# A change to a kernel

A Trainium2 kernel in raw Bass. Each change is traced through the code before it is run; then its result is given, and at the end why.

## The inputs

From the reference program:

~~~python
D_MODEL = 1024
BATCH = 1
SEQ = 512
DEPTH = 2
N_HEADS = 16
N_KV_HEADS = 2
HEAD_DIM = 64
GROUP = N_HEADS // N_KV_HEADS
ROT_DIM = HEAD_DIM // 4
ROPE_THETA = 500000.0
WINDOW = 128
BLOCK = 128
CONV_CH = D_MODEL // 2
CONV_WIDTH = 31
D_FF = -(-(8 * D_MODEL) // (3 * 256)) * 256
EPS = 1e-6
Q_W = N_HEADS * HEAD_DIM
KV_W = N_KV_HEADS * HEAD_DIM
IN_W = Q_W + 2 * KV_W + 2 * CONV_CH + 2 * D_MODEL
SPLITS = tuple(int(s) for s in np.cumsum([Q_W, KV_W, KV_W, CONV_CH, CONV_CH, D_MODEL])[:])
DEPTH_2 = 1
CHUNK = 128
RET_HEADS = 4
RET_DK = 128
RET_DV = 256
RET_QK_W = RET_HEADS * RET_DK
RET_V_W = RET_HEADS * RET_DV
SGU_GROUPS = 4
SGU_W = 1024
SGU_GW = SGU_W // SGU_GROUPS
D_FF_2 = 2816
CONV_W = 3
ROPE_BASE = 10000.0
IN_SPLITS = (RET_QK_W, RET_QK_W, RET_V_W, RET_V_W, SGU_W, SGU_W, D_MODEL, D_MODEL)
IN_W_2 = sum(IN_SPLITS)
_drawn_inputs = setup_inputs
def setup_inputs(seed=0):
    out = dict(first_inputs(seed))
    for name, value in second_inputs(seed + 1).items():
        if name != "x":
            out[name + "_2"] = value
    return out
def setup_inputs(seed=0):
    import zlib
    import numpy as np
    out = dict(_drawn_inputs(seed))
    spreads = {}
    factors = {'norm_mix': 3.009,
     'q_norm': 8.0,
     'k_norm': 8.0,
     'sinks': 18.089,
     'conv_ln_g': 3.41,
     'conv_ln_b': 3.681,
     'sgu_ln_b_2': 20.338,
     'b_spatial_2': 19.359,
     'conv_b_2': 4.06,
     'sgu_ln_g_2': 5.611,
     'g_post_mix_2': 3.79,
     'g_pre_ffn_2': 3.029,
     'g_post_ffn_2': 4.334}
    for name, (base, spread) in spreads.items():
        noise = np.random.default_rng([zlib.crc32(name.encode()), seed]).standard_normal(out[name].shape)
        drawn = base * np.exp(spread * noise) if base else spread * noise
        out[name] = __import__('jax').numpy.asarray(drawn.astype(out[name].dtype))
    for name, factor in factors.items():
        out[name] = (out[name] * factor).astype(out[name].dtype)
    return out
~~~

## The kernel

This version passes the check below. Parts that the changes do not touch are left out, as marked.

~~~python
from contextlib import ExitStack, contextmanager
import concourse.bass as bass
from concourse import mybir
import numpy as np
ALU = mybir.AluOpType
ACT = mybir.ActivationFunctionType
F32 = mybir.dt.float32
F32R = mybir.dt.float32r
P = 128
D = 1024
T = 512
KT = D // P
# ... lines 13 to 20 left out
FT = FF // P
# ... lines 22 to 26 left out
CH = 2048
# ... lines 28 to 42 left out
KEPT = 12
# ... lines 44 to 47 left out
N_CHUNKS = DEPTH * L_CHUNKS + S_CHUNKS
# ... lines 49 to 59 left out
    def count(self, sem):
        if sem.name not in self.counts:
            self.counts[sem.name] = Count(self.eng, sem)
        return self.counts[sem.name]
# ... lines 64 to 82 left out
        self.eng, self.sem, self.base, self.n = eng, sem, 0, 0
    def up(self, by=1):
        self.n += by
        return by
    def skip(self, by=1):
        self.n += by
    def next(self, by=1):
        self.n += by
        return self.base + self.n
    def now(self, back=0):
        return self.base + (self.n - back)
def program(nc, W, X, CONST, PARL, PARS, ROPE1, ROPE2, SGT, DIST, GOUT, OUT, strides):
    with ExitStack() as ctx:
# ... lines 96 to 103 left out
        raw = sb("w_raw", [P, 2, CH])
# ... lines 105 to 112 left out
        rstd = sb("rstd", [P, T])
# ... lines 114 to 116 left out
        tA = sb("tA", [P, T + 2])
        tB = sb("tB", [P, T + 2])
        tC = sb("tC", [P, T])
# ... lines 120 to 135 left out
        _, _, w3 = phase(("act_hi__", [P, FT, T], F32), ("act__", [P, FT - 2, T], F32), ("w_third_sum", [P, 2, CH // 4], F32))
# ... lines 137 to 180 left out
        def sem(name):
            return ctx.enter_context(nc.semaphore(name))
        s_x0 = sem("first_tile_loaded")
        s_xk = [sem("second_tile_loaded"), sem("third_tile_loaded"), sem("fourth_tile_loaded"),
                sem("two_tiles_loaded"), sem("x_loaded")]
        s_more = sem("first_more_loaded")
        s_rest = sem("first_rest_loaded")
        s_cst = sem("constants_loaded")
        s_par = sem("params_loaded")
# ... lines 190 to 195 stand in the diff
        s_half = sem("half_done")
        s_mmf = sem("tile_taken")
        s_ms = sem("misc_ready")
        s_msf = sem("misc_taken")
        s_fn = sem("scalar_value")
        s_val = sem("vector_value")
# ... lines 202 to 234 left out
        s_ao = sem("scalar_own")
        s_do = sem("vector_own")
# ... lines 237 to 252 left out
        s_so = sem("weight_operand_ready")
        s_ds = sem("weight_sum_by_vector")
# ... lines 255 to 257 left out
        s_sm = sem("strassen_product_ready")
        s_sc = sem("product_copied")
        s_sv = sem("product_taken")
# ... lines 261 to 287 left out
        OP = CH // 4
        A12, A22, A21, A11 = (slice(i * OP, (i + 1) * OP) for i in range(4))
# ... lines 290 to 315 left out
        def _(e):
            L = Loops(e, "sp", strides)
            w_free, raw_q, k_in, k_turned = (L.count(s) for s in (s_w, s_qr, s_kr, s_kt))
            operands = L.count(s_so)
            def load_free(n, slot, read, cols=CH):
                e.wait_ge(s_so, read)
                e.dma_start(raw[:, slot, 0:cols],
                            W[bass.ds(n, 1), :, 0:cols].rearrange("a p c -> (a p) c")).then_inc(s_raw[slot], 16)
# ... lines 324 to 326 left out
            def swap_halves(dst, src, told):
                for to, at in ((slice(0, DK // 2), slice(DK // 2, DK)), (slice(DK // 2, DK), slice(0, DK // 2))):
                    e.dma_start(dst[to, :], src[at, :]).then_inc(told, 16)
            def load(n, slot, cols=CH):
                e.wait_ge(s_w, w_free.next())
                e.dma_start(raw[:, slot, 0:cols],
                            W[bass.ds(n, 1), :, 0:cols].rearrange("a p c -> (a p) c")).then_inc(s_raw[slot], 16)
# ... lines 334 to 337 left out
            def first_weights(cs, landed):
                e.dma_start(raw[:, 0, cs], W[0:1, :, cs].rearrange("a p c -> (a p) c")).then_inc(landed, 16)
            def x_tiles(a, b, landed):
                e.dma_start(x[:, a:b, :], X[a:b].rearrange("k p t -> p k t")).then_inc(landed, 16)
# ... lines 342 to 347 left out
            first_weights(slice(CH // 2, CH), s_rest)
# ... lines 349 to 351 left out
            with L.loop(0, DEPTH) as l:
# ... lines 353 to 355 left out
                e.dma_start(parl[:], PARL[bass.ds(l, 1)].rearrange("a p c -> (a p) c")).then_inc(s_par, 16)
# ... lines 357 to 371 left out
                for c in range(QT):
                    e.wait_ge(s_qr, raw_q.next())
                    swap_pairs(swapped1, ssum[:])
                    load(n + (9 + c), (c + 1) % 2)
                load(n + (9 + QT), 1)
# ... lines 377 to 390 stand in the diff
                        pair_weights(n + (gate_up + 4) + i * 2 + c, c, operands.now(-1), operands.now(-3))
                        operands.skip(5)
                load_free(n + (L_CHUNKS - L_DOWN), 0, operands.now(-1), HALF)
                operands.skip(5)
                load_free(n + (L_CHUNKS - L_DOWN + 1), 1, operands.now(-1), HALF)
                operands.skip(2)
# ... lines 397 to 417 left out
            for hd in range(RH):
                for i, (to, src, told) in enumerate(((rqx, tA, s_sw), (ssum, tB, s_sk))):
                    e.wait_ge(s_mmf, DEPTH * L_MM + 8 + 8 + 8 + 16 + 2 + 4 * hd + i + 1)
                    swap_halves(to[:], src[:, 0:T], told)
# ... lines 422 to 431 left out
            for j in range(2 * TB):
                b, cs = j // 2, slice(j % 2 * T, j % 2 * T + T)
                e.wait_ge(s_fin, j + 1)
                e.dma_start(OUT[:, b, cs], zr[:, b, cs]).then_inc(s_out, 16)
            e.wait_ge(s_out, 16 * 2 * TB)
        @block.gpsimd
        def _(e):
            L = Loops(e, "pool", strides)
            sq_in, added, zeroed = L.count(s_sq), L.count(s_sum), L.count(s_zs)
            zero, own = L.count(s_zero), L.count(s_po)
# ... lines 442 to 452 stand in the diff
                e.dma_start(w3[:, a, :], W[n:n + 1, :, A11].rearrange("a p c -> (a p) c"),
                            accum_op=ALU.add).then_inc(s_a3[a], 16)
            def add_squares():
                e.wait_ge(s_zs, zeroed.next())
                for k in range(KT - 1):
# ... lines 458 to 463 left out
            def q_scale():
# ... lines 465 to 473 left out
                e.tensor_tensor(r, r, t, ALU.mult).then_inc(s_qn, scale.up())
            e.memset(tD[:], 0.0).then_inc(s_po, own.up())
            e.memset(tC[:, 0:P], 1.0).then_inc(s_po, own.up())
            e.memset(tC[:, P:2 * P], 0.0).then_inc(s_po, own.up())
            e.wait_ge(s_po, own.now())
            for kv, r in enumerate(kv_rows):
                e.memset(tC[r, P + kv * HD:P + kv * HD + HD], 1.0).then_inc(s_po, own.up())
# ... lines 481 to 483 left out
            for l in range(0, DEPTH):
# ... lines 485 to 489 left out
                for r in raws:
# ... lines 491 to 495 left out
                for r in raws:
                    r.skip(16 * (L_DOWN // 2))
                add_squares()
        @block.scalar
        def _(e):
# ... lines 501 to 506 stand in the diff
            root, gel, par, r2 = L.count(s_rs), L.count(s_gel), L.count(s_par), L.count(s_r2)
            high, sums = L.count(s_sh), L.count(s_ds)
            done, copies = L.count(s_sm), L.count(s_sc)
            thirds = [L.count(s_a3[0]), L.count(s_a3[1])]
            firsts = [L.count(s_a1[0]), L.count(s_a1[1])]
# ... lines 512 to 516 left out
            misc_taken.skip(1)
            def prep(slot, cols=CH, after_half=False):
                e.wait_ge(s_raw[slot], raws[slot].next(16))
# ... lines 520 to 523 left out
                e.activation(whi[:, slot, 0:cols], raw[:, slot, 0:cols], ACT.Copy).then_inc(s_whi, whi_out.up())
            def prep_out(c):
                e.wait_ge(s_raw[c % 2], raws[c % 2].next(16))
                e.wait_ge(s_mm, tiles.now())
                e.activation(wo[:, c, 0, :], raw[:, c % 2, :], ACT.Copy).then_inc(s_whi, whi_out.up())
            def prep_part(cs):
                e.activation(whi[:, 0, cs], raw[:, 0, cs], ACT.Copy).then_inc(s_whi, whi_out.up())
            def prep_rest():
                prep_part(slice(CH // 2, CH))
            def inverse_root(src, dst, signal=None):
                e.activation(src, src, ACT.Ln).then_inc(s_ao, own.up())
                e.wait_ge(s_ao, own.now())
                told = signal or fn
                e.activation(dst, src, ACT.Exp, scale=-0.5).then_inc(told.sem, told.up())
            def hi(dst, src, scale=1.0):
                e.activation(dst, src, ACT.Copy, scale=scale).then_inc(s_fn, fn.up())
# ... lines 540 to 544 left out
            def head_root():
                e.wait_ge(s_msf, misc_taken.next())
                e.activation(ks, kt, ACT.Ln).then_inc(s_ao, own.up())
                e.wait_ge(s_ao, own.now())
                e.activation(kr, ks, ACT.Exp, scale=-0.5).then_inc(s_ao, own.up())
                e.wait_ge(s_ao, own.now())
                e.activation(ks, kr, ACT.Square).then_inc(s_r2, r2.up())
            def up_gate(slot, cols=CH):
                tiles.skip(2)
                prep(slot, cols)
                e.wait_ge(s_mmf, taken.next(2))
                e.activation(tC[:], tB[:, 0:T], ACT.Sigmoid).then_inc(s_fn, fn.up())
            def exps(s, h):
                e.wait_ge(s_m, mxs.next())
                head = 2 * s + h
                hs = slice(4 * h, 4 * h + 4)
                e.activation(es[:, hs], ng[:, hs], ACT.Exp, bias=parl[:, A_SINK + head:A_SINK + head + 1])
                for n in range(TB):
# ... lines 563 to 565 left out
                    last = e.activation(p, p, ACT.Exp, bias=ng[:, j:j + 1], accum_out=ls[:, j:j + 1])
# ... lines 567 to 576 left out
            def raw_query():
                e.wait_ge(s_mm, tiles.next())
                e.activation(sq[:, 0, :], mm[0][:], ACT.Square).then_inc(s_sqq, sqq.up())
                e.activation(ssum[:], mm[0][:], ACT.Copy, scale=parl[:, A_QN:A_QN + 1]).then_inc(s_qr, raw_q.up())
            def scale_guess():
                e.wait_ge(s_hm, means.next())
                e.activation(qs[:, 1, :], qs[:, 0, :], ACT.Ln).then_inc(s_ao, own.up())
                e.wait_ge(s_ao, own.now())
                e.activation(qs[:, 1, :], qs[:, 1, :], ACT.Exp, scale=-0.5).then_inc(s_qx, guess.up())
# ... lines 586 to 592 left out
            for cs, told in ((slice(0, CH // 4), s_raw[0]), (slice(CH // 4, CH // 2), s_more)):
                e.dma_start(raw[:, 0, cs], W[0:1, :, cs].rearrange("a p c -> (a p) c")).then_inc(told, 16)
            e.preload_act_table_set(LN_EXP)
            e.wait_ge(s_po, 5)
            e.activation(onr[:, :, :], tC[:, 0:2 * P].rearrange("p (a b) -> p a b", a=2), ACT.Copy).then_inc(s_one, 1)
# ... lines 598 to 620 left out
            for l in range(0, DEPTH):
                e.preload_act_table_set(LN_EXP)
                e.wait_ge(s_msf, misc_taken.next())
                e.activation(rstd[:], ems, ACT.Ln).then_inc(s_ao, own.up())
                e.wait_ge(s_ao, own.now())
                e.activation(rstd[:], rstd[:], ACT.Exp, scale=-0.5).then_inc(s_fn, fn.up())
# ... lines 627 to 631 left out
                e.activation(sq[:, 1, :], pr[:, 0, 0:2, :].rearrange("p a b -> p (a b)"),
                             ACT.Square).then_inc(s_ao, own.up())
                e.wait_ge(s_ao, own.now())
# ... lines 635 to 690 left out
                misc_taken.skip(1)
                for t, dst in enumerate((tA[:, 0:T], tC[:], tD[:], sq[:, 0, :])):
# ... lines 693 to 696 left out
                e.wait_ge(s_msf, misc_taken.next())
                inverse_root(tB[:, 0:T], rstd_c)
                for t in range(CT):
                    e.wait_ge(s_val, val.next())
                    silu = e.activation(y[:, t, :], y[:, t, :], ACT.Silu, scale=parl[:, A_LG + t:A_LG + t + 1],
# ... lines 702 to 704 left out
                    else:
                        silu.then_inc(s_ao, own.up())
                        e.wait_ge(s_ao, own.now())
# ... lines 708 to 719 left out
                        prep(m // 4)
                def high_of(n, src):
                    e.activation(spot(whi, n), src, ACT.Copy).then_inc(s_sh, high.up())
                def copied_out(dst, src, product):
                    e.wait_ge(s_sm, done.now(-product))
# ... lines 725 to 730 stand in the diff
                    e.wait_ge(s_ds, sums.next())
                    e.activation(first_and_second_sum(whi), raw[:, p % 2, 2 * OP:CH], ACT.Copy).then_inc(s_sh, high.up())
                def other_highs(p):
                    e.activation(twelve_and_twenty_two(whi, p),
                                 raw[:, p % 2, 0:2 * OP].rearrange("p (b c) -> p b c", b=2),
                                 ACT.Copy).then_inc(s_sh, high.up())
                def third_high(p):
                    e.wait_ge(s_a3[p % 2], thirds[p % 2].next(16))
                    high_of(4, w3[:, p % 2, :])
# ... lines 740 to 742 left out
                def squared(m, d):
                    e.wait_ge(s_sum, added.next())
                    square(x[:, m, :], d)
                e.preload_act_table_set(LN_EXP)
                e.wait_ge(s_val, val.next())
                for k in range(HK):
# ... lines 749 to 754 left out
                    squared(k, 0)
# ... lines 756 to 760 left out
                    else:
                        landed(0)
                        e.wait_ge(s_mm, tiles.now())
                        high_of(0, raw[:, 0, A11])
# ... lines 765 to 771 left out
                    squared(HK + k, 1)
                    if k == 2:
                        e.wait_ge(s_ds, sums.next())
                        high_of(1, raw[:, 0, A21])
                        high_of(2, tA[:, 0:T])
                        high_of(3, raw[:, 0, A12])
# ... lines 778 to 780 left out
                high_of(6, raw[:, 0, A22])
# ... lines 782 to 787 left out
                e.wait_ge(s_ds, sums.next())
                high_of(5, tC[:])
                copied_out(copy_2[0], bank_x[0], 3)
                token_high(B22, k, x[:, KT - 1, second_half], g)
                copied_out(copy_5[0], bank_z[0], 2)
# ... lines 793 to 827 stand in the diff
                    e.wait_ge(s_val, val.next())
                    hi(tile(acth, m), tile(actf, m))
                def silu():
                    e.wait_ge(s_val, val.next())
                    e.activation(tC[:], tA[:, 0:T], ACT.Silu).then_inc(s_fn, fn.up())
                def gated_pair(p, m, split):
                    last = p == FT - 1
                    e.wait_ge(s_ds, sums.next())
                    e.wait_ge(s_sm, done.now(1))
                    high_of(5, raw[:, p % 2, A12])
# ... lines 838 to 844 stand in the diff
                    copied_out(copy_5[p % 2], bank_z[p % 2], 1)
                    copied_out(copy_2[p % 2], bank_x[p % 2], 3)
                    if not last:
# ... lines 848 to 853 stand in the diff
                        act_high(m)
                for p in range(2, FT):
                    gated_pair(p, p - 1, p > KEPT)
                def prep_down(slot, product):
                    landed(slot)
                    e.wait_ge(s_sm, done.now(-product))
                    e.activation(whi[:, slot, 0:HALF], raw[:, slot, 0:HALF], ACT.Copy).then_inc(s_whi, whi_out.up())
# ... lines 861 to 863 left out
                e.wait_ge(s_sm, done.now(-4))
# ... lines 865 to 870 left out
                done.skip(7)
# ... lines 872 to 892 left out
            for i in range(2):
                prep(0, after_half=True)
                if i == 0:
                    e.wait_ge(s_msf, misc_taken.next())
                    inverse_root(tD[:], rstd[:], signal=root)
# ... lines 898 to 906 left out
            inverse_root(mv[:, :, 1:2], mv[:, :, 1:2])
# ... lines 908 to 927 left out
            e.activation(sm[:, 1, :], sm[:, 0, :], ACT.Exp, scale=-1.0).then_inc(s_fn, fn.up())
# ... lines 929 to 933 left out
            def decay_table(hd):
                e.wait_ge(s_val, val.next())
                e.activation(dtab[:, hd, :], dtab[:, hd, :], ACT.Exp).then_inc(s_fn, fn.up())
# ... lines 937 to 945 left out
            def head_squares():
                for d in range(2):
                    e.wait_ge(s_val, val.next())
                    e.activation(sq[:, d, :], (tC, tD)[d][:], ACT.Square).then_inc(s_fn, fn.up())
                e.wait_ge(s_val, val.next())
                hi(sumh[:], sq[:, 0, :])
            def output_root():
                e.preload_act_table_set(LN_EXP)
                e.wait_ge(s_msf, misc_taken.next())
# ... lines 955 to 1025 left out
            def root_half(hs):
                e.wait_ge(s_msf, misc_taken.next())
# ... lines 1028 to 1055 left out
            e.wait_ge(s_msf, misc_taken.next())
# ... lines 1057 to 1060 left out
            def gelu():
                taken.skip(2)
                e.wait_ge(s_val, val.next())
                e.activation(tC[:], tC[:], ACT.Gelu_apprx_tanh).then_inc(s_fn, fn.up())
# ... lines 1065 to 1097 left out
        def _(e):
            L = Loops(e, "dve", strides)
            whi_in, w_out, tiles, taken = L.count(s_whi), L.count(s_w), L.count(s_mm), L.count(s_mmf)
            misc, misc_taken, fn, val = L.count(s_ms), L.count(s_msf), L.count(s_fn), L.count(s_val)
# ... lines 1102 to 1105 left out
            raw_q, sums, means, scale, dens = (L.count(s) for s in (s_qr, s_hs, s_hm, s_qn, s_rl))
# ... lines 1107 to 1109 left out
            highs, operands, wsums = L.count(s_sh), L.count(s_so), L.count(s_ds)
            done, copies, products = L.count(s_sm), L.count(s_sc), L.count(s_sv)
# ... lines 1112 to 1115 left out
            e.sem_inc(s_sv, 8)
# ... lines 1117 to 1119 left out
            e.sem_inc(s_msf, 1)
# ... lines 1121 to 1137 left out
            def take(dst, bank, op_in=None):
                e.wait_ge(s_mm, tiles.next())
                TT(dst, four[bank], rstd[:] if op_in is None else op_in, ALU.mult).then_inc(s_mmf, taken.up())
# ... lines 1141 to 1148 left out
            def lo(dst, src, hi_, out=None):
                e.wait_ge(s_fn, fn.next())
                told = out or sub
# ... lines 1152 to 1212 left out
            for l in range(0, DEPTH):
# ... lines 1214 to 1249 left out
                def newton():
                    e.wait_ge(s_r2, r2.next())
                    e.wait_ge(s_msf, misc_taken.now())
# ... lines 1253 to 1278 left out
                TS(kt, kt, 1.0 / HD, None, ALU.mult).then_inc(s_msf, misc_taken.up())
# ... lines 1280 to 1304 left out
                for c in range(QT):
# ... lines 1306 to 1323 left out
                    e.wait_ge(s_hs, sums.next())
# ... lines 1325 to 1329 left out
                    TT(tC[:], swapped1, rope1[:, 1, :], ALU.mult).then_inc(s_do, own.up())
                    e.wait_ge(s_mmf, taken.now())
                    e.wait_ge(s_do, own.now())
                    TT(qr[:, c % 2, :], tB[:, 0:T], tC[:], ALU.add).then_inc(s_q, qo.up())
# ... lines 1334 to 1347 left out
                TT(tC[:], y[:, 0, :], y[:, 1, :], ALU.add).then_inc(s_do, own.up())
# ... lines 1349 to 1355 left out
                TT(tC[:], tC[:], y[:, 2, :], ALU.add).then_inc(s_do, own.up())
                convolve(TAPS_B[5])
                e.wait_ge(s_do, own.now())
                TT(tC[:], tC[:], y[:, 3, :], ALU.add).then_inc(s_rot, rot.up())
# ... lines 1360 to 1362 left out
                TS(tB[:, 0:T], mi[:], 1.0 / CONV_CH, None, ALU.mult).then_inc(s_msf, misc_taken.up())
                e.wait_ge(s_msf, misc_taken.now())
# ... lines 1365 to 1371 left out
                TT(tA[:, 0:T], tA[:, 0:T], sq[:, 0, :], ALU.add).then_inc(s_rot, rot.up())
# ... lines 1373 to 1409 left out
                def low_of(n, src):
                    e.wait_ge(s_sh, highs.next())
                    TT(spot(wlo, n), src, r32(spot(whi, n)), ALU.subtract).then_inc(s_so, operands.up())
# ... lines 1413 to 1415 left out
                def new_x_by_halves(m, d):
                    e.wait_ge(s_mm, tiles.next())
                    for h, told in ((second_half, val), (first_half, taken)):
                        TT(x[:, m, h], mm[d][:, h], x[:, m, h], ALU.add).then_inc(told.sem, told.up())
# ... lines 1420 to 1438 left out
                def second_sum(p):
                    a = p % 2
                    e.wait_ge(s_a1[a], firsts[a].next(16))
                    e.wait_ge(s_so, operands.now(1))
                    TT(raw[:, a, A11], raw[:, a, A11], raw[:, a, A21], ALU.add).then_inc(s_ds, wsums.up())
# ... lines 1444 to 1450 left out
                def first_lows(p):
                    e.wait_ge(s_sh, highs.next())
                    TT(first_and_second_sum(wlo), raw[:, p % 2, 2 * OP:CH], r32(first_and_second_sum(whi)),
                       ALU.subtract).then_inc(s_so, operands.up())
                def other_lows(p):
                    e.wait_ge(s_sh, highs.next())
                    TT(twelve_and_twenty_two(wlo, p), raw[:, p % 2, 0:2 * OP].rearrange("p (b c) -> p b c", b=2),
                       r32(twelve_and_twenty_two(whi, p)), ALU.subtract).then_inc(s_so, operands.up())
                def fourth_sum(p, second):
                    a = p % 2
                    e.wait_ge(s_so, operands.now())
                    TT(raw[:, a, A12], raw[:, a, A12], second, ALU.add).then_inc(s_ds, wsums.up())
                def gate_sum(p, product):
                    e.wait_ge(s_sm, done.now(-product))
                    e.wait_ge(s_sc, copies.now(-3))
                    halves = lambda t: t.rearrange("p (h c) -> p h c", h=2)
                    TT(halves(tA[:, 0:T]), banks_yz[p % 2], halves(copies_12[p % 2]), ALU.add).then_inc(s_sv, products.up())
                    copies.skip(3)
                def gate_scaled():
                    TT(tA[:, 0:T], tA[:, 0:T], rstd[:], ALU.mult).then_inc(s_val, val.up())
                def gate_takes(p, product):
                    gate_sum(p, product)
                    e.wait_ge(s_sv, products.now())
                    gate_scaled()
                def act_of(p, m, product, told, silu):
                    e.wait_ge(s_fn, silu)
                    e.wait_ge(s_sm, done.now(-product))
                    TT(tile(actf, m, 0, TH), bank_x[p % 2], tC[:, 0:TH], ALU.mult).then_inc(s_sv, products.up())
                    TT(tile(actf, m, TH, T), tB[:, 0:TH], tC[:, TH:T], ALU.mult).then_inc(told.sem, told.up())
                def act_low(m):
                    lo(tile(actl, m), tile(actf, m), tile(acth, m))
                def up_takes(p, product, copy):
                    e.wait_ge(s_sm, done.now(-product))
                    e.wait_ge(s_sc, copies.now(-copy))
                    TT(tB[:, 0:TH], bank_x[p % 2], copy_5[p % 2], ALU.add).then_inc(s_sv, products.up())
                TS(minus_g, parl[:, A_GF:A_GF + KT], -1.0, None, ALU.mult).then_inc(s_val, val.up())
                e.wait_ge(s_val, val.now())
                for k in range(HK - 1):
# ... lines 1489 to 1493 left out
                    if k == 2:
                        e.wait_ge(s_a1[0], firsts[0].next(16))
                        TT(tA[:, 0:T], raw[:, 0, A11], raw[:, 0, A21], ALU.add).then_inc(s_ds, wsums.up())
                        e.wait_ge(s_ds, wsums.now())
                        TT(tC[:], raw[:, 0, A12], tA[:, 0:T], ALU.add).then_inc(s_ds, wsums.up())
# ... lines 1499 to 1509 left out
                low_of(0, raw[:, 0, A11])
                low_of(1, raw[:, 0, A21])
                low_of(2, tA[:, 0:T])
                new_x(k, 0)
                difference(k)
                low_of(3, raw[:, 0, A12])
# ... lines 1516 to 1521 left out
                low_of(6, raw[:, 0, A22])
                sum_token_low(T3, k)
                low_of(4, w3[:, 0, :])
                low_of(5, tC[:])
                token_low(B22, k, x[:, KT - 1, second_half], g)
                sum_token_low(T4, k)
                low_of(0, raw[:, 1, A11])
                low_of(1, raw[:, 1, A21])
                up_takes(0, 5, 3)
# ... lines 1531 to 1556 stand in the diff
                    low_of(5, raw[:, p % 2, A12])
                    low_of(0, raw[:, (p + 1) % 2, A11])
                    silu = fn.next()
                    low_of(4, w3[:, p % 2, :])
                    second_sum(p + 1)
                    act_of(p - 1, m, 2, val if split else own, silu)
# ... lines 1563 to 1566 left out
                    fourth_sum(p + 1, raw[:, (p + 1) % 2, A11])
                    up_takes(p, 5, 2)
                    done.skip(7)
# ... lines 1570 to 1574 left out
                low_of(5, raw[:, 1, A12])
                silu = fn.next()
                low_of(4, w3[:, 1, :])
                act_of(FT - 2, FT - 2, 2, val, silu)
                act_low(FT - 2)
                up_takes(FT - 1, 5, 2)
# ... lines 1581 to 1589 left out
                done.skip(7)
# ... lines 1591 to 1594 left out
                def down(m, d, cols=HALF):
# ... lines 1596 to 1601 left out
                    scaled = (tA, tB)[d][:, 0:T]
                    TT(scaled, mm[d][:], rstd[:], ALU.mult).then_inc(s_mmf, taken.up())
# ... lines 1604 to 1654 left out
            for c in range(KT // 2):
# ... lines 1656 to 1658 left out
                TT(tD[:], tA[:, 0:T], us[:, ct, :], ALU.mult).then_inc(s_val, val.up())
# ... lines 1660 to 1709 left out
            def turn_a(dst, src, scale):
                e.wait_ge(s_mmf, taken.now())
                STT(dst[:], src[:, 0:T], scale, rope2[:, 0, :], ALU.mult, ALU.mult).then_inc(s_do, own.up())
            def turn_b(dst, src, swap, landed, scale, dst_hi, dst_lo):
                e.wait_ge(landed.sem, landed.next(32))
                STT(src[:, 0:T], swap[:], scale, rope2[:, 1, :], ALU.mult, ALU.mult).then_inc(s_do, own.up())
# ... lines 1716 to 1718 left out
            def output_variance():
                e.wait_ge(s_ms, misc.next())
                TS(sq[:, 0, :], mi[:], 1.0 / DV, EPS * DV * DV, ALU.mult, ALU.add).then_inc(s_msf, misc_taken.up())
# ... lines 1722 to 1729 left out
            for hd in range(RH):
# ... lines 1731 to 1771 left out
                e.tensor_copy(tC[:], ob[:]).then_inc(s_val, val.up())
# ... lines 1773 to 1798 left out
            for m in range(KT):
                take(tA[:, 0:T], m % 2, ar[:, m, :])
                e.wait_ge(s_mmf, taken.now())
                TT(tD[:], tA[:, 0:T], msgu[:, m, :], ALU.add).then_inc(s_val, val.up())
# ... lines 1803 to 1808 left out
            for cs, told, by in ((slice(0, CH // 2), s_oh, 1), (slice(CH // 2, CH), s_w, w_out.up())):
                TT(wo[:, 1, 1, cs], raw[:, 1, cs], r32(wo[:, 1, 0, cs]), ALU.subtract).then_inc(told, by)
# ... lines 1811 to 1819 left out
            def half_norm(hs):
                e.wait_ge(s_ms, misc.next())
                TS(tD[:, hs], mi[:, hs], 1.0 / D, EPS, ALU.mult, ALU.add).then_inc(s_msf, misc_taken.up())
# ... lines 1823 to 1874 left out
            def take_up(src, bank):
                e.wait_ge(s_mm, tiles.next())
                TT(src[:, 1:T + 1], bank, rstd[:], ALU.mult).then_inc(s_mmf, taken.up())
# ... lines 1878 to 1882 left out
            def gated_product():
                e.wait_ge(s_do, own.now())
                e.wait_ge(s_fn, fn.next())
                TT(tD[:], tC[:], tD[:], ALU.mult).then_inc(s_val, val.up())
            def gated_conv(m, b0, c):
                take_up(tA, up_banks[c][0])
                three_taps(b0, tA, tC).then_inc(s_val, val.up())
# ... lines 1890 to 1901 left out
            three_taps(B_CV + 8 * (FT - 1), tA, tC).then_inc(s_val, val.up())
# ... lines 1903 to 1908 left out
            for b, pair in enumerate(rows):
                for d, bank in enumerate(pair):
                    cs = slice(d * T, d * T + T)
# ... lines 1912 to 1915 left out
                    TT(zr[:, b, cs], bank, gout[:, cs], ALU.mult).then_inc(s_do, own.up())
                e.wait_ge(s_fn, fn.next())
                e.wait_ge(s_do, own.now())
                for d in range(2):
                    cs = slice(d * T, d * T + T)
# ... lines 1921 to 1923 left out
        def _(e):
            L = Loops(e, "pe", strides)
            w_in, tiles, half, taken = L.count(s_w), L.count(s_mm), L.count(s_half), L.count(s_mmf)
            misc, misc_taken, inp, sub, rot = (L.count(s) for s in (s_ms, s_msf, s_in, s_sub, s_rot))
# ... lines 1928 to 1930 left out
            sums, k_turned, k_doubled = (L.count(s) for s in (s_hs, s_kt, s_kd))
            combos, operands, done = L.count(s_cmb), L.count(s_so), L.count(s_sm)
            copies, products, kept = L.count(s_sc), L.count(s_sv), L.count(s_cv)
# ... lines 1934 to 1944 left out
            def product(bank, slot, at, hi_, lo_, ks, ready=None, first=True, last=True):
                for j, k in enumerate(ks):
                    if ready is not None:
                        told = ready[k >= KEPT] if isinstance(ready, tuple) else ready
                        e.wait_ge(told.sem, told.next())
# ... lines 1950 to 1953 left out
            def out_tile(bank, slot, at, hi_, lo_, n_k, ready=None):
                e.wait_ge(s_mmf, taken.next())
                product(bank, slot, at, hi_, lo_, range(n_k), ready).then_inc(s_mm, tiles.up())
            def small(lhs, rhs, src=None):
                if src is not None:
                    e.wait_ge(src.sem, src.next())
                e.wait_ge(s_msf, misc_taken.next())
                MM(mi[:], lhs, rhs, start=True, stop=True).then_inc(s_ms, misc.up())
            def sum_halves(j, low):
                e.wait_ge(s_rot, rot.next())
                e.wait_ge(s_msf, misc_taken.next())
                MM(mi[:], onr[:, j, :], sumh[:], start=True, stop=False)
                MM(mi[:], onr[:, j, :], low, start=False, stop=True).then_inc(s_ms, misc.up())
            def tile_with_sum(bank, slot, at, n, low, j=0):
# ... lines 1968 to 1970 left out
                product(bank, slot, at + n, xh, xl, range(n, KT), first=False).then_inc(s_mm, tiles.up())
# ... lines 1972 to 1975 left out
            def first_pair():
# ... lines 1977 to 1981 left out
                for d in range(2):
                    e.wait_ge(s_w, w_in.next())
                    product(2 + d, 1, KT * d, xh, xl, range(KT)).then_inc(s_mm, tiles.up())
                    if d == 0:
                        e.wait_ge(s_cst, 16)
                        e.wait_ge(s_msf, misc_taken.now(-1))
# ... lines 1988 to 1997 left out
            def down():
                def two(ready):
                    for d in range(2):
                        e.wait_ge(s_w, w_in.next())
                        e.wait_ge(s_mmf, taken.next())
                        if ready is not None:
                            e.wait_ge(s_sv, products.now(0 if d else 3))
# ... lines 2005 to 2012 left out
            def times(out, n, o, start, ready=None):
                for k in range(HK):
                    if ready is not None:
                        e.wait_ge(s_cmb, combos.now(-ready(k)))
                    a = slice(k * P, k * P + P)
                    ins = mm3(out, spot(whi, n)[:, a], spot(wlo, n)[:, a], token_operand(HIGH, o, k),
                              token_operand(LOW, o, k), start and k == 0, k == HK - 1, skip_group_check=True)
                ins.then_inc(s_sm, done.up())
            def operand(n):
                e.wait_ge(s_so, operands.now(-n))
            def first_gated_pair():
                later = lambda i: lambda k: 7 * k + i
                e.wait_ge(s_mmf, taken.now(-1))
                operand(1)
                times(bank_x[0], 0, B11, True, later(1))
                operand(2)
                times(bank_z[0], 1, T1, True, later(2))
                e.wait_ge(s_sc, copies.now(-1))
                operand(3)
                times(bank_x[0], 2, T2, False, later(4))
                operand(4)
                times(bank_y[0], 3, B21, True, later(3))
                e.wait_ge(s_sc, copies.now(-2))
                operand(6)
                times(bank_x[0], 4, T3, False, later(5))
                e.wait_ge(s_sc, copies.now(-3))
                operand(7)
                times(bank_z[0], 5, B22, False, later(6))
                operand(8)
# ... lines 2042 to 2044 left out
                products.skip(1)
            def second_gated_pair():
                e.wait_ge(s_sv, products.now(2))
                operand(9)
                times(bank_z[1], 1, T1, True)
                combos.skip(7 * HK)
                e.wait_ge(s_sv, products.now())
                e.wait_ge(s_cmb, combos.now())
                times(bank_x[0], 6, T4, False)
                sum_halves(0, ssr[:])
# ... lines 2055 to 2067 stand in the diff
                times(bank_x[0], 0, B11, True)
                operands.skip(16)
                copies.skip(3)
                products.skip(3)
            def gated_pair(p):
                a = p % 2
                last = p == FT - 1
                e.wait_ge(s_sv, products.now(2))
                operand(-1)
                times(bank_z[a], 1, T1, True)
                e.wait_ge(s_sv, products.now())
# ... lines 2079 to 2081 left out
                operand(0)
                times(bank_y[a], 3, B21, True)
                e.wait_ge(s_sc, copies.now(-3))
                operand(2 if last else 3)
# ... lines 2086 to 2088 left out
                e.wait_ge(s_sv, products.now(-3 if last else -2))
# ... lines 2090 to 2093 left out
                operands.skip(2 if last else 5)
                copies.skip(3)
                products.skip(5 if last else 3)
            def attend(s):
                heads = (slice(0, 64), slice(64, 128))
# ... lines 2099 to 2104 left out
                for n in range(TB):
                    w0 = P if n == 0 else 0
                    qt = slice(n * P, (n + 1) * P)
                    kb = slice(max(n - 1, 0) * P, (n + 1) * P)
# ... lines 2109 to 2112 left out
            def head_sums():
# ... lines 2114 to 2116 left out
                ins.then_inc(s_hs, sums.up())
# ... lines 2118 to 2124 left out
            def weigh(s):
                if s == QT - 1:
                    e.wait_ge(s_pc, copied.next(2))
                for j in range(TB):
                    n = 2 * P if j + 1 < TB else P
                    cs = slice(256 * j, 256 * j + n)
                    for h in range(2):
                        ins = MM(ob[h * HD:(h + 1) * HD, j * P:j * P + n], va[:, j, s // 4, 0:HD], pt[:, h, cs],
# ... lines 2133 to 2208 left out
            def token_major(slot, bank, b, ready=None, free=taken):
                e.wait_ge(free.sem, free.next())
# ... lines 2211 to 2273 left out
            def retain(hd):
# ... lines 2275 to 2287 left out
                for mb in range(TB):
                    cs = slice(mb * P, (mb + 1) * P)
# ... lines 2290 to 2296 left out
                for d, dst in ((0, ob[:]), (1, spf[0][:, 0:T])):
                    for mb in range(TB):
                        cs = slice(d * P, (d + 1) * P)
# ... lines 2300 to 2322 left out
            def small_half(hs):
                e.wait_ge(s_rot, rot.next())
                e.wait_ge(s_msf, misc_taken.next())
# ... lines 2326 to 2460 left out
def kernel(**inputs):
# ... lines 2462 to 2464 left out
    W = np.zeros((N_CHUNKS, P, CH), np.float32)
# ... lines 2466 to 2474 left out
        W[at[0]] = m[:, c0:c0 + 256].reshape(KT, P, 256).transpose(1, 0, 2).reshape(P, CH)
# ... lines 2476 to 2543 left out
        W[at[0]] = a["w_down_2"][2 * c * P:2 * (c + 1) * P].reshape(2, P, D).transpose(1, 0, 2).reshape(P, CH)
# ... lines 2545 to 2572 left out
~~~

## The check

Each version is built for the chip and then run in the instruction-level simulator with its race detector on. The run must end, and the outputs must be finite and agree with the reference within bounds. A version can fail by a data race, a semaphore race, a deadlock, NaN or inf, wrong values, a read of memory that it has not written, or a refusal by the build. The simulator fills memory that was never written with NaN and refuses most reads of bytes that still belong to an earlier tile. The race detector takes semaphore waits and drains, with what follows from them, as order. Queue order serves between TensorE's matmuls and transposes, except in the row-tile case below; on another engine it does not order a compute instruction's write after an earlier compute instruction's read, whatever the distance. It also counts as data races, when nothing orders them, two engines on one PSUM bank and 32-partition quadrant, reads included; two matmuls from different row tiles of one tiling mode into one bank and quadrant; and two Pool instructions in which different Q7 cores both read or both write the same 16 partitions, the cores being counted from each operand's start partition. A wait on an engine's compute instruction covers its earlier compute instructions. Most reads of SBUF or PSUM bytes last written under another tensor's name are refused, padding included.

## Change 1, to the kernel above

~~~diff
--- before.py
+++ after.py
@@ -190,6 +190,7 @@
         s_tab = sem("sgu_tables_loaded")
         s_tab2 = sem("ret_tables_loaded")
         s_raw = [sem("raw_loaded0"), sem("raw_loaded1")]
+        s_front = [sem("front_half_loaded0"), sem("front_half_loaded1")]
         s_whi = sem("w_hi_ready")
         s_w = sem("w_ready")
         s_mm = sem("tile_ready")
@@ -377,14 +378,17 @@
                 gate_up = GATE_UP
                 stage(n + (10 + QT), (gate_up + 2 - 10 - QT) // 2)
                 def pair_weights(n_pair, slot, free, free_third):
-                    load_free(n_pair, slot, free)
+                    e.wait_ge(s_so, free)
+                    for cs, told in ((slice(2 * OP, CH), s_front[slot]), (slice(0, 2 * OP), s_raw[slot])):
+                        e.dma_start(raw[:, slot, cs],
+                                    W[bass.ds(n_pair, 1), :, cs].rearrange("a p c -> (a p) c")).then_inc(told, 16)
                     e.wait_ge(s_so, free_third)
                     e.dma_start(w3[:, slot, :], W[bass.ds(n_pair, 1), :, A21].rearrange("a p c -> (a p) c")).then_inc(s_w3[slot], 16)
                 for slot in range(2):
                     e.dma_start(w3[:, slot, :],
                                 W[bass.ds(n + (gate_up + slot), 1), :, A21].rearrange("a p c -> (a p) c")).then_inc(s_w3[slot], 16)
                 pair_weights(n + (gate_up + 2), 0, operands.now(-5), operands.now(-6))
-                pair_weights(n + (gate_up + 3), 1, operands.now(-13), operands.now(-12))
+                pair_weights(n + (gate_up + 3), 1, operands.now(-12), operands.now(-13))
                 operands.skip(16)
                 with L.loop(0, L_GU // 2 - 2) as i:
                     for c in range(2):
@@ -442,11 +446,16 @@
             guess, scale = L.count(s_qx), L.count(s_qn)
             begun = [L.count(s_w3[0]), L.count(s_w3[1])]
             raws = [L.count(s_raw[0]), L.count(s_raw[1])]
+            fronts = [L.count(s_front[0]), L.count(s_front[1])]
             e.sem_inc(s_sum, 2)
             added.skip(2)
             def sums_by_dma(l, p):
                 a, n = p % 2, l * L_CHUNKS + GATE_UP + p
-                e.wait_ge(s_raw[a], raws[a].next(16))
+                raws[a].skip(16)
+                if p < 2:
+                    e.wait_ge(s_raw[a], raws[a].now())
+                else:
+                    e.wait_ge(s_front[a], fronts[a].next(16))
                 e.dma_start(raw[:, a, A21], W[n:n + 1, :, A22].rearrange("a p c -> (a p) c"),
                             accum_op=ALU.add).then_inc(s_a1[a], 16)
                 e.wait_ge(s_w3[a], begun[a].next(16))
@@ -501,6 +510,7 @@
             L = Loops(e, "act", strides)
             whi_out, tiles, half, taken = L.count(s_whi), L.count(s_mm), L.count(s_half), L.count(s_mmf)
             raws = [L.count(s_raw[0]), L.count(s_raw[1])]
+            fronts = [L.count(s_front[0]), L.count(s_front[1])]
             misc_taken, fn, val, own = L.count(s_msf), L.count(s_fn), L.count(s_val), L.count(s_ao)
             sqq, sq_out, added = L.count(s_sqq), L.count(s_sq), L.count(s_sum)
             scores, mxs, ex, turned, copied, gate = (L.count(s) for s in (s_s, s_m, s_e, s_pt, s_pc, s_ga))
@@ -725,6 +735,8 @@
                     e.activation(dst, src, ACT.Copy).then_inc(s_sc, copies.up())
                 def landed(slot):
                     e.wait_ge(s_raw[slot], raws[slot].next(16))
+                def front_landed(slot):
+                    e.wait_ge(s_front[slot], fronts[slot].next(16))
                 def token_high(o, k, src, scale=1.0):
                     hi(token_operand(HIGH, o, k), src, scale)
                 def first_and_second_high(p):
@@ -793,35 +805,38 @@
                 sum_token_high(T4, k)
                 landed(1)
                 high_of(0, raw[:, 1, A11])
-                squared(KT - 1, 1)
                 e.wait_ge(s_a1[1], firsts[1].next(16))
                 firsts[1].skip(16 * (FT // 2 - 1))
                 high_of(1, raw[:, 1, A21])
+                squared(KT - 1, 1)
                 sum_hi()
                 e.wait_ge(s_ds, sums.next())
                 high_of(2, raw[:, 1, A11])
                 copied_out(copy_1[1], bank_x[1], 7)
+                e.wait_ge(s_ds, sums.next())
+                e.wait_ge(s_sm, done.now(-6))
+                high_of(5, tA[:, 0:T])
                 e.wait_ge(s_sm, done.now(-4))
                 other_highs(1)
                 done.skip(7)
                 copied_out(copy_5[1], bank_z[1], 1)
                 e.wait_ge(s_sm, done.now(2))
                 third_high(1)
+                e.wait_ge(s_sm, done.now())
+                front_landed(0)
+                high_of(0, raw[:, 0, A11])
+                e.wait_ge(s_msf, misc_taken.next())
+                e.activation(tC[:], tC[:], ACT.Ln).then_inc(s_ao, own.up())
                 copied_out(copy_2[1], bank_x[1], 3)
-                e.wait_ge(s_ds, sums.next())
-                e.wait_ge(s_sm, done.now(1))
-                high_of(5, raw[:, 1, A12])
-                e.wait_ge(s_msf, misc_taken.next())
-                inverse_root(tC[:], rstd[:])
+                e.wait_ge(s_ao, own.now())
+                e.activation(rstd[:], tC[:], ACT.Exp, scale=-0.5).then_inc(s_fn, fn.up())
                 e.preload_act_table_set(SILU)
-                e.wait_ge(s_sm, done.now())
-                landed(0)
-                high_of(0, raw[:, 0, A11])
                 e.wait_ge(s_val, val.next())
                 e.activation(tC[:], tA[:, 0:T], ACT.Silu).then_inc(s_fn, fn.up())
                 e.wait_ge(s_sm, done.now(-3))
                 first_and_second_high(2)
                 e.wait_ge(s_sm, done.now(-4))
+                landed(0)
                 other_highs(2)
                 done.skip(7)
                 def act_high(m):
@@ -838,7 +853,7 @@
                     copied_out(copy_1[p % 2], bank_x[p % 2], 0)
                     if not last:
                         e.wait_ge(s_sm, done.now())
-                        landed((p + 1) % 2)
+                        front_landed((p + 1) % 2)
                         high_of(0, raw[:, (p + 1) % 2, A11])
                     silu()
                     third_high(p)
@@ -848,6 +863,7 @@
                         e.wait_ge(s_sm, done.now(-3))
                         first_and_second_high(p + 1)
                         e.wait_ge(s_sm, done.now(-4))
+                        landed((p + 1) % 2)
                         other_highs(p + 1)
                         done.skip(7)
                     if split:
@@ -1531,26 +1547,27 @@
                 add_square(KT - 2)
                 add_square(KT - 1)
                 second_sum(1)
+                e.wait_ge(s_ds, wsums.now())
+                TT(tA[:, 0:T], raw[:, 1, A12], raw[:, 1, A11], ALU.add).then_inc(s_ds, wsums.up())
                 lo(ssr[:], ssum[:], sumh[:], rot)
                 low_of(2, raw[:, 1, A11])
+                low_of(5, tA[:, 0:T])
                 other_lows(1)
-                low_of(4, w3[:, 1, :])
-                fourth_sum(1, raw[:, 1, A11])
                 mean_square(D, tC[:])
+                e.wait_ge(s_so, operands.now(1))
                 gate_sum(0, 6)
                 done.skip(7)
-                low_of(5, raw[:, 1, A12])
-                e.wait_ge(s_sv, products.now())
+                low_of(4, w3[:, 1, :])
+                low_of(0, raw[:, 0, A11])
                 e.wait_ge(s_fn, fn.next())
                 gate_scaled()
-                low_of(0, raw[:, 0, A11])
                 first_silu = fn.next()
                 second_sum(2)
                 act_of(0, 0, 2, own, first_silu)
                 first_lows(2)
+                up_takes(1, 5, 2)
                 other_lows(2)
                 fourth_sum(2, raw[:, 0, A11])
-                up_takes(1, 5, 2)
                 done.skip(7)
                 def gated_pair(p, m, split):
                     gate_takes(p - 1, 1)
@@ -2055,13 +2072,12 @@
                 e.wait_ge(s_sc, copies.now(-1))
                 operand(10)
                 times(bank_x[1], 2, T2, False)
-                operand(11)
+                operand(12)
                 times(bank_y[1], 3, B21, True)
                 e.wait_ge(s_sc, copies.now(-3))
-                operand(12)
+                operand(13)
                 times(bank_x[1], 4, T3, False)
                 e.wait_ge(s_sc, copies.now(-2))
-                operand(13)
                 times(bank_z[1], 5, B22, False)
                 operand(14)
                 e.wait_ge(s_sv, products.now(-2))
~~~

### Trace

1. Hunks in order.
 - New pair `s_front`.
 - SP `pair_weights`: one load becomes two, columns 2*OP:CH (A21, A11) on `s_front`, 0:2*OP (A12, A22) on `s_raw`. Pair 3 thresholds swap to -12 and -13.
 - Pool `sums_by_dma`: `s_front` for p >= 2.
 - ACT: `fronts` and `front_landed`; pair 1 reordered; spot 5 high now from `tA`; `inverse_root(tC, rstd)` split around a copy.
 - ACT loop: front wait before `high_of(0)`, back wait before `other_highs`.
 - DVE: pair 1 fourth sum goes to `tA`; `low_of(5)` and `low_of(4)` change order; `wait_ge(s_sv, products.now())` removed, `wait_ge(s_so, operands.now(1))` added; `up_takes(1, 5, 2)` moved before `other_lows(2)`.
 - PE: operand thresholds 12, 13, and none before slot 5.

2. `s_so` count. Pair 0 gives 1 to 7: spots 0, 1, 2, 3, 6, 4, 5. Then spot 0 = 8, spot 1 = 9, spot 2 = 10, spot 5 = 11, `other_lows(1)` = 12, spot 4 = 13, spot 0 of pair 2 = 14, `first_lows(2)` = 15, `other_lows(2)` = 16. PE waits 12 for spot 3, 13 for spot 4, and spot 5 (11) is covered; 14 precedes the last product. `operands.skip(16)` agrees.

3. SP reuse. Raw slot 1 is last read by `other_lows(1)` = 12 and w3 slot 1 by spot 4 = 13, so `now(-12), now(-13)` fit. In the steady loop `low_of(5)` is operand 1 and `low_of(4)` is 3, matching -1 and -3.

4. Do the halves match their readers? A12, A22, A21, A11 are blocks 0 to 3, so the front half holds A21 and A11. Pool accumulates into A21 after `s_front`; ACT reads A11 after `front_landed`; `second_sum` waits `s_a1`, and A11 landed under the same `s_front` increment as A21. A12 and A22 are read by `other_highs` after `landed`, and `fourth_sum` waits the later `s_so`. For pair 1 the new read of A12 is covered because Pool at p = 1 waits the full `s_raw`, then `s_a1[1]` reaches DVE.

5. Can `s_front` be met by a later load? The next load of a slot needs the `s_so` count of that pair, which follows both ACT's front wait and, through `s_a1`, Pool's. Closed. Pool's `raws[a].skip(16)` then `now()` equals the old `next(16)` for p < 2.

6. `s_sh` order: ACT gives spots 0, 1, 2, 5, other, 4, 0, first, other; DVE takes the same order. `s_ds`: pair 0 two sums, `second_sum(1)` = 3, the new `tA` sum = 4, `second_sum(2)` = 5, `fourth_sum(2)` = 6; ACT consumes 4 at `high_of(5, tA)`. Both close.

7. Products on `s_sm`: pair 0 spots 0 to 5 are 1 to 6, B11 of pair 1 is 7, T1 is 8, T4 with spot 6 is 9, T2 is 10, B21 is 11, T3 is 12, B22 is 13, B11 of pair 2 is 14. `high_of(5, tA)` waits 6, the last user of spot 5. `third_high(1)` waits 7-2 = 5; `high_of(0, raw[:, 0, A11])` waits 7. Closed.

8. New write of `tA` on DVE: its pair 0 readers finish by operand 3; `second_sum(1)` waits `s_so` at 9-1 = 8, covering them. `gate_sum(0, 6)` overwrites `tA` after `operands.now(1)` = 11, the `low_of(5, tA)` itself, and that one followed ACT's high. Closed as far as the printed lines show; `add_square` is left out.

9. Deadlock? `low_of(4)` now follows `mean_square` and `gate_sum(0, 6)`. `gate_sum` needs product 6 and three copies; `mean_square` needs PE's `sum_halves(0, ssr[:])`, placed before T2, whose `rot` comes from the earlier `lo(ssr...)`. PE needs operand 13 only at product 12. No cycle.

10. `gate_sum` writes `tA`; `gate_scaled` reads and rewrites it. The removed wait was `e.wait_ge(s_sv, products.now())`. Now two lows stand between, with waits on `s_sh` and `s_fn`. ACT's chain to those covers `mean_square`'s `s_msf` and product 10, and PE before product 10 waits only the `s_sv` of `up_takes(0, 5, 3)`, since `products.skip(1)` counts that one. So no semaphore carries the completion of `gate_sum`. The Trainium skill's VectorE page says DRAIN does not make a same-engine read after write safe, though it measured one intervening op as removing the stale read. Suspect, but not certain under the detector.

11. `up_takes(1, 5, 2)` moved. The order is now
 `act_of(0, 0, 2, own, first_silu)`, `first_lows(2)`, `up_takes(1, 5, 2)`, `other_lows(2)`, `fourth_sum(2, ...)`.
 `act_of` ends with `TT(tile(actf, m, TH, T), tB[:, 0:TH], tC[:, TH:T], ALU.mult).then_inc(told.sem, ...)`, a read of `tB[:, 0:TH]` told on `own` (`s_do`). `up_takes` does `TT(tB[:, 0:TH], bank_x[p % 2], copy_5[p % 2], ALU.add)`, a write of the same bytes. Is the read finished by some wait?

12. Formerly `fourth_sum` stood between, with `e.wait_ge(s_so, operands.now())` = 16, a wait on a DVE instruction later than `act_of`, which covered the read. Now the waits between are:
 - `first_lows(2)`: `s_sh` of `first_and_second_high(2)`. ACT reached that after `sums.next()` (`second_sum(2)`, issued before `act_of`), product 10, and the silu, whose `s_val` came from `gate_scaled`. None follows `act_of`.
 - `up_takes`: `s_sm` at 7+5 = 12, and `s_sc` for `copy_5[1]`. PE waits for `act_of`'s `s_sv` only in `products.now(-2)`, after operand 14 and before product 14. Product 12 needs operand 13, before `act_of`. `copy_5[1]` needs product 8.
 Nothing waits on `s_do` here, and its next waiter is not in this stretch.

13. So the read of `tB` and the overwrite are two DVE instructions with only queue order between them, which the check does not take for a write after a read at any distance. The steady loop keeps `fourth_sum` before `up_takes`. The tail `act_of(FT - 2, FT - 2, 2, val, silu)` is followed by `act_low`, whose `s_fn` wait follows ACT's read after `s_val`. Only the pair 1 site has lost its order, in each layer.

14. Counts, slots and thresholds of the new loading scheme close, and no hang appears. The `tB` overwrite of step 13 holds on every schedule; the lost `s_sv` wait of step 10 is a second suspect of the same kind, met slightly earlier if counted. The forecast is a data race on SBUF within the Vector engine.

Verdict before the run: it fails with a data race (chance of passing: 5 in 100).

### Result

The version failed with a data race.

~~~text
RaceCondition: Single-core race (core 0)
READ(tA) without proper synchronization with prior op WRITE(tA) which is DVE instruction #553, but this READ is only synchronized with DVE instructions through #552.
Prior Instruction I-5117 : DVE TensorTensor wait:S[product_copied]>=3 out=[dt.float32@tA_set:[[514, 128], [1, 512]]] in=[dt.float32@sp0_set:[[1024, 128], [512, 2], [1, 256]], dt.float32@tD_set:[[512, 128], [1, 512]]] op=AluOpType.add  update:S[product_taken]++1
Current Instruction I-5123 : DVE TensorTensor wait:S[scalar_value]>=62 out=[dt.float32@tA_set:[[514, 128], [1, 512]]] in=[dt.float32@tA_set:[[514, 128], [1, 512]], dt.float32@rstd_set:[[512, 128], [1, 512]]] op=AluOpType.mult  update:S[vector_value]++1
~~~

## Trying a fix

Step 10 found it: I-5117, DVE #553, is `gate_sum(0, 6)` writing `tA`, and I-5123 is `gate_scaled`, whose `scalar_value` wait covers only #552. The removed `s_sv` wait returns. Step 13's `tB` overwrite is mended too, by a wait on `act_of`'s `s_do`.

~~~diff
--- before.py
+++ after.py
@@ -1560,4 +1560,5 @@
                 low_of(4, w3[:, 1, :])
                 low_of(0, raw[:, 0, A11])
+                e.wait_ge(s_sv, products.now())
                 e.wait_ge(s_fn, fn.next())
                 gate_scaled()
@@ -1566,4 +1567,5 @@
                 act_of(0, 0, 2, own, first_silu)
                 first_lows(2)
+                e.wait_ge(s_do, own.now())
                 up_takes(1, 5, 2)
                 other_lows(2)
~~~

`products.now()` is the count of `gate_sum`, so its write of `tA` completes before `gate_scaled`. `own.now()` is the count of `act_of`, so its read of `tB` completes before `up_takes`. Both waits concern earlier Vector instructions, change no count and can close no cycle. The remaining risk is a further fault of the new order, most likely in left-out lines such as the banks, `add_square` or the steady products. Chance of passing: 85 in 100.

The patched version passed the check.

The run confirms that the patched version passes; it was not run on a chip. The `s_sv` wait orders the reported `tA` pair and the `s_do` wait orders the `tB` pair of steps 11 to 13, so the patch cures both. No run tested the `s_do` line alone, so its need rests on the trace. The new loading scheme and the moved `up_takes(1, 5, 2)` stay; the lows may still overlap the Scalar engine's work.

## Why change 1 failed

The deciding rule comes from the check: semaphore waits and drains, with what follows from them, count as order. Instructions that merely stand between two Vector accesses do not. Before the change, `e.wait_ge(s_sv, products.now())` protected the `tA` pair, and the `s_so` wait in `fourth_sum(2, ...)` protected `tB`.

On a chip, harm from the reported pair is unlikely. The Trainium skill's VectorE page says DRAIN does not secure a same-engine read after write, but measured that one intervening Vector op removed the stale read. Here two lows intervene. Not run on a chip.

The trace in hindsight. The forecast was right. Step 10 found the reported pair, the deleted wait, and that "no semaphore carries the completion of `gate_sum`".

Step 10's "not certain under the detector" is false. By the check's stated rule, its own finding already made the race certain. Step 14's "a second suspect", placed behind `tB`, understates it for the same reason: this race is the one reported, and it comes first in program order.

The `tB` finding of steps 11 to 13 recounts correctly: 16 for the former `fourth_sum` wait, 12 for the product, 8 for the copy. The message does not name that pair. The patched version mends both at once, so no run showed the `tB` pair by itself; by the printed lines it is likely a real second fault. Step 8 rested partly on the left-out `add_square`.

To carry over. When a same-engine wait is deleted, or an access is moved within the stream of an engine other than TensorE, list the remaining waits and drains between the two accesses. For two compute instructions at least one must order the second access after the first one's completion, directly or through other engines; the other waits need not. For this checker, intervening instructions alone are no order there; queue order serves between TensorE's matmuls and transposes, except in the row-tile case that the check names.
